# A change to a kernel

A Trainium2 kernel in raw Bass. Each change is traced through the code before it is run; then its result is given, and at the end why.

## The inputs

From the reference program:

~~~python
D_MODEL = 1024
BATCH = 1
SEQ = 128
DEPTH = 1
DEC_BATCH = 1
DEC_SEQ = 256
PAST_LEN = 128
GRID_W = 64
FOURIER_WIDTH = D_MODEL
N_FOURIER_GROUPS = 8
FOURIER_GROUP_DIM = FOURIER_WIDTH // N_FOURIER_GROUPS
N_RET_HEADS = D_MODEL // 256
RET_HEAD_DIM = 128
RET_WIDTH = N_RET_HEADS * RET_HEAD_DIM
CHUNK = 128
IN_WIDTH = FOURIER_WIDTH + 4 * RET_WIDTH + 2 * D_MODEL
N_EXPERTS = 64
N_EXPERT_GROUPS = 8
TOPK_GROUPS = 4
TOP_K = 8
EXPERT_DIM = 256
SHARED_DIM = 256
ROUTED_SCALE = 2.5
ROPE_BASE = 10000.0
EPS = 1e-6
kernel_name = 'hybrid_fnet_retention_moe_diffusion_step'
_drawn_inputs = setup_inputs
def setup_inputs(seed: int = 0) -> dict:
    key = jax.random.key(seed)
    ks = jax.random.split(key, 32)
    f32 = jnp.float32
    n = lambda i, shape, s: jax.random.normal(ks[i], shape, f32) * s
    gam = 1.0 - 2.0 ** (-5.0 - jnp.arange(N_RET_HEADS, dtype=f32))
    decay0 = jnp.log(gam) - jnp.log1p(-gam)
    st_shape = (DEC_BATCH, DEPTH, N_RET_HEADS, RET_HEAD_DIM, RET_HEAD_DIM)
    return {
        'x_prompt': n(0, (BATCH, SEQ, D_MODEL), 1.0),
        'x_sample': n(1, (DEC_BATCH, DEC_SEQ, D_MODEL), 1.0),
        'state_ret_fwd': n(2, st_shape, 0.5),
        'state_ret_bwd': n(3, st_shape, 0.5),
        'c': n(4, (DEC_BATCH, D_MODEL), 1.0),
        'c_ctx': n(5, (D_MODEL,), 1.0),
        'w_ada': n(6, (DEPTH, D_MODEL, 6 * D_MODEL), 0.5 * D_MODEL ** -0.5),
        'b_ada': n(7, (DEPTH, 6 * D_MODEL), 0.02),
        'norm1_g': 1.0 + n(8, (DEPTH, D_MODEL), 0.01),
        'norm2_g': 1.0 + n(9, (DEPTH, D_MODEL), 0.01),
        'w_in': n(10, (DEPTH, D_MODEL, IN_WIDTH), D_MODEL ** -0.5),
        'ret_decay_fwd': decay0[None] + n(11, (DEPTH, N_RET_HEADS), 0.01),
        'ret_decay_bwd': decay0[None] + n(12, (DEPTH, N_RET_HEADS), 0.01),
        'ret_gn_g': 1.0 + n(13, (DEPTH, RET_WIDTH), 0.01),
        'w_four_out': n(14, (DEPTH, FOURIER_WIDTH, D_MODEL), FOURIER_WIDTH ** -0.5),
        'w_ret_out': n(15, (DEPTH, RET_WIDTH, D_MODEL), RET_WIDTH ** -0.5),
        'w_out': n(16, (DEPTH, D_MODEL, D_MODEL), D_MODEL ** -0.5),
        'w_router': n(17, (DEPTH, D_MODEL, N_EXPERTS), D_MODEL ** -0.5),
        'router_bias': n(18, (DEPTH, N_EXPERTS), 0.01),
        'w_exp_gate': n(19, (DEPTH, N_EXPERTS, D_MODEL, EXPERT_DIM), D_MODEL ** -0.5),
        'w_exp_up': n(20, (DEPTH, N_EXPERTS, D_MODEL, EXPERT_DIM), D_MODEL ** -0.5),
        'w_exp_down': n(21, (DEPTH, N_EXPERTS, EXPERT_DIM, D_MODEL), EXPERT_DIM ** -0.5),
        'w_shared_gate': n(22, (DEPTH, D_MODEL, SHARED_DIM), D_MODEL ** -0.5),
        'w_shared_up': n(23, (DEPTH, D_MODEL, SHARED_DIM), D_MODEL ** -0.5),
        'w_shared_down': n(24, (DEPTH, SHARED_DIM, D_MODEL), SHARED_DIM ** -0.5),
        'final_norm_g': 1.0 + n(25, (D_MODEL,), 0.01),
    }
def setup_inputs(seed=0):
    import zlib
    import numpy as np
    out = dict(_drawn_inputs(seed))
    spreads = {}
    factors = {'state_ret_fwd': 5.785,
     'state_ret_bwd': 4.86,
     'norm1_g': 5.297,
     'norm2_g': 3.075,
     'ret_gn_g': 6.639,
     'final_norm_g': 5.604}
    for name, (base, spread) in spreads.items():
        noise = np.random.default_rng([zlib.crc32(name.encode()), seed]).standard_normal(out[name].shape)
        drawn = base * np.exp(spread * noise) if base else spread * noise
        out[name] = __import__('jax').numpy.asarray(drawn.astype(out[name].dtype))
    for name, factor in factors.items():
        out[name] = (out[name] * factor).astype(out[name].dtype)
    return out
~~~

## The kernel

This version passes the check below. Parts that the changes do not touch are left out, as marked.

~~~python
import numpy as np
import concourse.bass as bass
from concourse import mybir
from concourse.alu_op_type import AluOpType as ALU
from contextlib import ExitStack
F32 = mybir.dt.float32
BF16 = mybir.dt.bfloat16
I32 = mybir.dt.int32
ACT = mybir.ActivationFunctionType
AX = mybir.AxisListType
P = 128
D = 1024
KC = D // P
CTX, LAT = 128, 256
T = CTX + LAT
TT = T // P
H = 4
RW = H * P
G = 8
E = 64
EG = 8
TOPG = 4
ED = 256
SLOTS = 64
EPS = 1e-6
ROUTED_SCALE = 2.5
# ... lines 27 to 29 left out
BIG = 3.0e38
# ... lines 31 to 37 left out
def constants():
    a = np.arange
    parts = {}
# ... lines 41 to 48 left out
    parts["dft_lat"] = np.concatenate([both[0], both[1]], 1)
    nf = P // 4
    inv = np.float32(ROPE_BASE) ** (-a(nf, dtype=np.float32) / np.float32(nf))
    t = a(LAT)
    ar = (t // GRID_W).astype(np.float32)[:, None] * inv[None]
    ac = (t % GRID_W).astype(np.float32)[:, None] * inv[None]
    ang = np.concatenate([ar, ar, ac, ac], 1).astype(np.float64)
    sign = np.where((a(P) // nf) % 2 == 0, -1.0, 1.0)
    cos, sin = np.cos(ang), np.sin(ang) * sign
    parts["rope_cos"] = np.concatenate([cos[:P], cos[P:]], 1)
    parts["rope_sin"] = np.concatenate([sin[:P], sin[P:]], 1)
    parts["before"] = (a(P)[:, None] < a(P)[None]).astype(float)
    parts["slot"] = np.tile(a(SLOTS)[None], (P, 1))
    nr = T // SLOTS
    parts["tie"] = np.tile((a(EG)[None] < a(EG)[:, None]).astype(float).reshape(1, -1), (P, 1))
# ... lines 64 to 71 stand in the diff
        n += v.shape[1]
        out.append(v.astype(np.float32))
    return np.concatenate(out, 1), at
def distances():
    delta = np.arange(3 * P)[None] - P - np.arange(P)[:, None]
    return np.concatenate([np.maximum(delta, 0), np.maximum(-delta, 0)], 1).astype(np.float32)
CONST_AT = constants()[1]
NCONST = max(b for _, b in CONST_AT.values())
PIECES = (["ada2", "ada3", "ada0", "ada1"] + [f"win{i}" for i in range(6)]
          + ["win6", "four0", "win7", "four1", "win8", "win9", "ret", "ada4", "ada5", "out0", "out1",
             "ada8", "ada9", "ada6", "ada7", "ada10", "ada11", "sgu", "sd"])
PIECE_AT = {name: n for n, name in enumerate(PIECES)}
def psum_tiles():
# ... lines 85 to 91 stand in the diff
        out.extend([(f"h1T{t}0", "A"), (f"h1T{t}1", "V")])
    out.extend((f"uf{g}", "A") for g in range(G))
    for g in range(G + 1):
        if g < G:
            out.extend([(f"chan{g}a", "V"), (f"chan{g}b", "V")])
        if g > 0:
            out.append((f"pos{g - 1}", "A"))
    for n, eng in (("q", "V"), ("k", "V"), ("v", "A"), ("sw", "A")):
        out.extend((f"{n}{t}", eng) for t in range(TT))
    for t in range(TT):
        out.extend([(f"qT{t}", "A"), (f"kT{t}", "V")])
    out.extend([("state0", "A"), ("state1", "A"), ("sc_ctx", "V")])
    out.extend((f"sc_lat{h}", "V") for h in range(H))
# ... lines 105 to 113 stand in the diff
    out.extend((f"mix{n}{t}", "V") for n in range(2) for t in range(TT))
    mod("sc2")
    mod("sh2")
    mod("g2")
    for t in range(TT):
        out.extend([(f"h2T{t}0", "A"), (f"h2T{t}1", "V")])
    out.append(("logits", "A"))
    out.extend((f"sgu{t}", "V") for t in range(TT))
    out.extend([("rank", "V"), ("count", "V"), ("start", "V"), ("table", "V")])
    out.extend((f"shT{t}", "A") for t in range(TT))
    out.extend((f"sd{t}{n}", "A") for t in range(TT) for n in range(2))
    out.append(("index", "A"))
    return out
TILES = psum_tiles()
TILE_AT = {name: n for n, (name, _) in enumerate(TILES)}
TURN = {}
for _n, (_name, _eng) in enumerate(TILES):
    TURN[_name] = sum(e == _eng for _, e in TILES[:_n + 1])
# ... lines 132 to 137 left out
def trunk_kernel(nc, A, outs, consts, dists):
    y_prompt, y_sample, new_f, new_b = outs
    ctx = ExitStack()
    with ctx:
        def sb(name, shape, dt=F32):
            return ctx.enter_context(nc.sbuf_tensor(name, shape, dt))
        ring = sb("ring", [P, NSLOT * EXPERT])
        C = sb("consts_sb", [P, NCONST])
        x = sb("x", [P, TT, D])
        hT = sb("hT", [P, KC, T])
        U = sb("U", [P, 3072])
        Fm = sb("Fm", [P, 3072])
        VG = sb("VG", [P, 3072])
        QK = sb("QK", [P, 3072])
        DT = sb("DT", [P, H, 3 * P])
        MB = sb("MB", [P, 1024])
        S0 = sb("S0", [P, 2, H, P])
        AB = sb("AB", [P, 2, 768])
# ... lines 156 to 162 stand in the diff
        rows_now = sb("rows_now", [P, NSLOT], I32)
        tab = sb("tab", [1, 2 * MAXOV + 1], I32)
        ps = [ctx.enter_context(nc.psum_tensor(f"bank{i}", [P, 512], F32)) for i in range(BANKS)]
        h2_rows = nc.dram_tensor("h2_rows", [ROWS, 512], F32, kind="Internal").ap()
        y_rows = nc.dram_tensor("y_rows", [ROWS, 512], F32, kind="Internal").ap()
        sems = {}
        def sem(name):
            if name not in sems:
                sems[name] = ctx.enter_context(nc.semaphore(name))
            return sems[name]
        def const(name, rows=P):
            a, b = CONST_AT[name]
            return C[0:rows, a:b]
        ident = const("ident")
        cols = const("cols")
# ... lines 178 to 184 left out
        g_nat = VG[:, 1536:3072].rearrange("p (t n) -> p t n", t=TT)
        qT = QK[:, 0:1536].rearrange("p (h t) -> p h t", h=H)
        kT = QK[:, 1536:3072].rearrange("p (h t) -> p h t", h=H)
        retT = qT
# ... lines 189 to 194 left out
        gn_col = small[:, 48:52]
        s8 = small[:, 56:136].rearrange("p (n c) -> p n c", c=8)
        hst = small[:, 136:184].rearrange("p (n c) -> p n c", c=4)
        AB1 = AB[:, :, :].rearrange("p a b -> p (a b)")
        def rows_of(buf, at):
            return buf[:, at:at + 2048].rearrange("p (c n) -> p c n", c=2)
        DTf = DT[:, :, :].rearrange("p h n -> p (h n)")
        S0f = S0[:, :, :, :].rearrange("p a h e -> p (a h e)")
        wr = DTf[:, 1024:1536].rearrange("p (k e) -> p k e", k=KC)
        dist = U[:, 2048:2816]
        slot_ov = AB[:, :, :].rearrange("p a b -> p (a b)")[:, 1024:1408]
        tmpg = S0f[:, 0:2 * T].rearrange("p (b t) -> p b t", b=2)
        M6 = S0f[:, :].bitcast(BF16)[:, 0:TT * E * 6].rearrange("p (t e n) -> p t e n", t=TT, e=E)
        state_sb = MB[:, :].rearrange("p (d h e) -> p d h e", d=2, h=H)
# ... lines 209 to 220 stand in the diff
        onehot = Fm[:, :].bitcast(BF16).rearrange("p (b c e s) -> p b c e s", b=2, c=TT, e=QUAD)
        xg = [QK[:, 0:512], QK[:, 512:1024]]
        xT = [QK[:, 1024:1536].rearrange("p (k s) -> p k s", k=4), QK[:, 1536:2048].rearrange("p (k s) -> p k s", k=4)]
        ysh = QK[:, 2048:3072]
        sg = [VG[:, 0:256], VG[:, 256:512]]
        hid = [VG[:, 512:768], VG[:, 768:1024]]
        hidT = [VG[:, 1024:1152].rearrange("p (j s) -> p j s", j=2), VG[:, 1152:1280].rearrange("p (j s) -> p j s", j=2)]
        yb = [VG[:, 1280:1792], VG[:, 1792:2304]]
        index_sb = VG[:, 2304:2688].rearrange("p (e n) -> p e n", n=6)
        ov_sb = VG[:, 2688:3072].rearrange("p (e n) -> p e n", n=6)
        s_silu = AB1[:, 0:256]
        s_hid = [AB1[:, 256:512], AB1[:, 512:768], AB1[:, 768:1024]]
        s_hidT = AB1[:, 1024:1280].rearrange("p (j t) -> p j t", j=2)
        fin_g = AB1[:, 0:1024]
        R = DTf.rearrange("p (n c e) -> p n c e", n=8, c=TT)
        r_score, r_bias, r_mask, r_rep, r_sel, r_w, r_rank, r_x = [R[:, n, :, :] for n in range(8)]
        rbf = sb("rbf", [E, 3 * MAXOV], BF16)
        ov_m6 = sb("ov_m6", [P, TT, 6], BF16)
# ... lines 239 to 245 stand in the diff
        w_out = A["w_out"].rearrange("o (k p) n -> (o p) k n", p=P)
        w_ret = A["w_ret_out"].rearrange("o (k p) n -> (o p) k n", p=P)
        w_sg = A["w_shared_gate"].rearrange("o (p k) n -> (o p) k n", p=P)
        w_su = A["w_shared_up"].rearrange("o (p k) n -> (o p) k n", p=P)
        w_sd = A["w_shared_down"].rearrange("o (p k) n -> (o p) k n", p=P)
        w_eg = A["w_exp_gate"].rearrange("o e (p k) f -> (o e p) (k f)", p=P)
        w_eu = A["w_exp_up"].rearrange("o e (p k) f -> (o e p) (k f)", p=P)
        w_ed = A["w_exp_down"].rearrange("o e (p j) d -> (o e p) (j d)", p=P)
        b_ada = A["b_ada"]
# ... lines 255 to 257 left out
        def piece_landed(eng, name, parts=1):
# ... lines 259 to 269 left out
        def emptied(eng, name):
            eng.wait_ge(sem(f"emptied_{TILES[TILE_AT[name]][1]}"), TURN[name])
        def computed(eng, name):
            eng.wait_ge(sem("tile_done"), TILE_AT[name] + 1)
        for name in ("tile_done", "emptied_A", "emptied_V"):
# ... lines 275 to 287 left out
        def _(sp):
            for n, name in enumerate(PIECES):
# ... lines 290 to 305 left out
                elif name == "ret":
                    sp.dma_start(piece(name).rearrange("p (k n) -> p k n", k=H), w_ret).then_inc(landed, 16)
# ... lines 308 to 342 left out
        def scatter_add(pool, s):
            stand_alone(pool, "pool_passed")
            pool.indirect_dma_start(y_rows, bass.IndirectOffsetOnAxis(rows_now[:, s:s + 1], 0), yb[s % 2], None,
                                    bounds_check=ROWS - 1, compute_op=ALU.add).then_inc(sem("scattered"), 16)
        @block.gpsimd
        def _(pool):
            pool.dma_start(C[:, :], consts).then_inc(sem("consts_in"), 16)
            pool.dma_start(cond[:, 0, :], A["c_ctx"].rearrange("(p k) -> p k", p=P)).then_inc(sem("cond_in"), 16)
            pool.dma_start(cond[:, 1, :], A["c"].rearrange("o (p k) -> (o p) k", p=P)).then_inc(sem("cond_in"), 16)
            def bias_rows(name):
                i, _, bias, gain, _ = SECTION[name]
# ... lines 354 to 360 stand in the diff
            pool.dma_start(x[:, 1:3, :], A["x_sample"][0, :, :].rearrange("(t p) d -> p t d", p=P)).then_inc(sem("x_in"), 16)
            pool.dma_start(dist, dists).then_inc(sem("dist_in"), 16)
            pool.dma_start(dec[:, 0:4], A["ret_decay_fwd"][0:1, :].broadcast_to([P, H])).then_inc(sem("decay_in"), 16)
            pool.dma_start(dec[:, 4:8], A["ret_decay_bwd"][0:1, :].broadcast_to([P, H])).then_inc(sem("decay_in"), 16)
            pool.dma_start(S0[:, 0, :, :], A["state_ret_fwd"][0, 0].rearrange("h d e -> d h e")).then_inc(sem("state_in"), 16)
            pool.dma_start(S0[:, 1, :, :], A["state_ret_bwd"][0, 0].rearrange("h d e -> d h e")).then_inc(sem("state_in"), 16)
            pool.dma_start(gn_col, A["ret_gn_g"].rearrange("o (h p) -> (o p) h", p=P), allow_slow_non_contiguous=True).then_inc(sem("gn_in"), 16)
            pool.dma_start(bias_row[:, :], A["router_bias"][0:1, :].broadcast_to([P, E])).then_inc(sem("router_in"), 16)
            nc.gpsimd.memset(AB1[:, 0:512], 0.0).then_inc(sem("zeros"), 1)
            pool.wait_ge(sem("zeros"), 1)
            pool.dma_start(h2_rows[2 * T:ROWS, :], AB1[:, 0:512]).then_inc(sem("pads_written"), 16)
            pool.dma_start(y_rows[2 * T:ROWS, :], AB1[:, 0:512]).then_inc(sem("pads_written"), 16)
            pool.wait_ge(sem("pads_written"), 32)
            emptied(pool, "state1")
# ... lines 375 to 380 left out
            pool.dma_start(wr, A["w_router"].rearrange("o (p k) e -> (o p) k e", p=P)).then_inc(sem("router_in"), 16)
# ... lines 382 to 394 left out
            pool.dma_start(fin_g, A["final_norm_g"].rearrange("(o n) -> o n", o=1).broadcast_to([P, D])).then_inc(sem("fin_in"), 16)
# ... lines 396 to 433 left out
        def _(pe):
            mm = nc.tensor.matmul
            turn = [0]
            def bank(name):
                n = TILE_AT[name]
                assert n == turn[0], (name, TILES[turn[0]])
                turn[0] += 1
                if n >= BANKS:
                    before, eng = TILES[n - BANKS]
                    pe.wait_ge(sem(f"emptied_{eng}"), TURN[before])
                return ps[n % BANKS]
            def done(ins):
                ins.then_inc(sem("tile_done"), 1)
            def section(name):
                i, row, _, _, _ = SECTION[name]
                for j in range(2):
                    w = piece(f"ada{i + j}").rearrange("p (k n) -> p k n", k=KC)
# ... lines 451 to 457 stand in the diff
                else:
                    pe.wait_ge(sem(f"{name}_row"), 2)
# ... lines 460 to 468 stand in the diff
                for t in range(TT):
                    pe.wait_ge(sem(f"h{n}_ready"), t + 1)
                    for half in range(2):
                        o = bank(f"h{n}T{t}{half}")
                        for k in range(4):
                            kk = half * 4 + k
                            ins = nc.tensor.transpose(o[:, k * P:(k + 1) * P], HN[n][t][:, kk * P:(kk + 1) * P], ident)
                        done(ins)
            transposed(1)
            emptied(pe, "h1T20")
            emptied(pe, "h1T21")
            def features(tile, w, m, rhs, kc):
                o = bank(tile)
                for k in range(kc):
                    ins = mm(o[:, 0:T], w[:, k, m * P:(m + 1) * P], rhs[:, k, :], start=(k == 0), stop=(k == kc - 1))
# ... lines 484 to 546 left out
            o = bank("o0")
            for h in range(H):
                ins = mm(o[:, h * P:(h + 1) * P], sc_sb[:, 4, h * P:(h + 1) * P], v_nat[:, 0, h * P:(h + 1) * P], start=True, stop=True)
            done(ins)
            pe.wait_ge(sem("state_in"), 32)
            for t in (1, 2):
                o = bank(f"o{t}")
                for h in range(H):
                    emptied(pe, f"sc_lat{h}")
                    for j in range(2):
                        ins = mm(o[:, h * P:(h + 1) * P], sc_sb[:, h, j * LAT + (t - 1) * P:j * LAT + t * P],
                                 v_nat[:, 1 + j, h * P:(h + 1) * P], start=(j == 0), stop=(j == 1))
                done(ins)
                for d, name in ((0, "cross_f"), (1, "cross_b")):
                    o = bank(f"{name}{t}")
# ... lines 562 to 573 stand in the diff
                if m % 4 == 0:
                    piece_landed(pe, f"win{6 + i}")
# ... lines 576 to 581 stand in the diff
                if m % 4 == 0:
                    piece_landed(pe, f"win{8 + i}")
                if m == 0:
                    piece_landed(pe, "ret")
                features(f"gr{m}", piece(f"win{8 + i}").rearrange("p (k n) -> p k n", k=KC), m % 4, hT, KC)
                features(f"ro{m}", piece("ret").rearrange("p (k n) -> p k n", k=H), m, retT, H)
            section("g1")
            pe.wait_ge(sem("merged"), KC)
            for n in range(2):
                w = piece(f"out{n}").rearrange("p (k n) -> p k n", k=KC)
                piece_landed(pe, f"out{n}")
                for t in range(TT):
                    o = bank(f"mix{n}{t}")
                    for k in range(KC):
                        ins = mm(o[:, :], mergedT[:, k, t * P:(t + 1) * P], w[:, k, :], start=(k == 0), stop=(k == KC - 1))
# ... lines 597 to 682 left out
            def gate_up(b, s, uses):
                par = s % 2
                wg, wu, _ = expert(s)
# ... lines 686 to 702 left out
            def down(b, s, uses):
                par = s % 2
                _, _, wd = expert(s)
# ... lines 706 to 739 left out
        def _(act):
            chain = [0]
            turns = [0]
            def link(ins):
                chain[0] += 1
                ins.then_inc(sem("act_chain"), 1)
                act.wait_ge(sem("act_chain"), chain[0])
            def tile(name):
                act.wait_ge(sem("tile_done"), TILE_AT[name] + 1)
                return ps[TILE_AT[name] % BANKS]
            def emptied_by(ins, name):
                assert TURN[name] == turns[0] + 1, name
                turns[0] += 1
                ins.then_inc(sem("emptied_A"), 1)
            def spread(name):
                rows = SECTION[name][4]
                for c in range(2):
                    for j in range(2):
                        n = f"{name}_row{c}{j}"
# ... lines 759 to 765 stand in the diff
                    act.wait_ge(sem("ssq1"), t)
                nc.scalar.activation(junk[1], x[:, t, :], ACT.Square, accum_out=ssq[:, t:t + 1]).then_inc(sem("ssq1"), 1)
            act.wait_ge(sem("dec_abs"), 1)
            nc.scalar.activation(s8[:, 1, :], s8[:, 0, :], ACT.Exp, scale=-1.0).then_inc(sem("dec_exp"), 1)
            act.wait_ge(sem("dec_u"), 1)
            nc.scalar.activation(s8[:, 3, :], s8[:, 2, :], ACT.Ln).then_inc(sem("dec_ln"), 1)
            act.wait_ge(sem("dec_args"), 1)
            nc.scalar.activation(DTf, DTf, ACT.Exp).then_inc(sem("decays"), 1)
# ... lines 774 to 780 stand in the diff
                    name = f"h{n}T{t}0"
                    o = tile(name)
                    emptied_by(nc.scalar.copy(hT[:, 0:4, t * P:(t + 1) * P], o[:, :].rearrange("p (k t) -> p k t", k=4)), name)
            hT_half(1)
            for g in range(G):
                name = f"uf{g}"
                o = tile(name)
                emptied_by(nc.scalar.copy(uT[:, g, :], o[:, 0:T]), name)
            for g in range(G):
                name = f"pos{g}"
                o = tile(name)
                emptied_by(nc.scalar.copy(fmixT[:, g, :], o[:, 0:T]), name)
            for t in range(TT):
                o = tile(f"v{t}")
                emptied_by(nc.scalar.copy(v_nat[:, t, :], o[:, :]), f"v{t}")
            for t in range(TT):
                o = tile(f"sw{t}")
                emptied_by(nc.scalar.activation(g_nat[:, t, :], o[:, :], ACT.Silu), f"sw{t}")
            for t in range(TT):
                o = tile(f"qT{t}")
                emptied_by(nc.scalar.mul(qT[:, :, t * P:(t + 1) * P], o[:, :].rearrange("p (h t) -> p h t", h=H), float(P) ** -0.5), f"qT{t}")
            for d in range(2):
                o = tile(f"state{d}")
                emptied_by(nc.scalar.copy(state_sb[:, d, :, :], o[:, :].rearrange("p (h e) -> p h e", h=H)), f"state{d}")
# ... lines 805 to 807 left out
            for kind in ("gf", "gr"):
                for m in range(KC):
                    n = m + (KC if kind == "gr" else 0)
                    if n >= 2:
                        emptied(act, f"{'fo' if n - 2 < KC else 'ro'}{(n - 2) % KC}")
# ... lines 813 to 819 stand in the diff
                act.wait_ge(sem("x1_ready"), t + 1)
                if t:
                    act.wait_ge(sem("ssq2"), t)
                nc.scalar.activation(junk[2], x[:, t, :], ACT.Square, accum_out=ssq[:, t:t + 1]).then_inc(sem("ssq2"), 1)
            act.wait_ge(sem("var2"), 1)
# ... lines 825 to 827 left out
            emptied_by(nc.scalar.activation(r_score, o[:, 0:TT * E].rearrange("p (t e) -> p t e", t=TT), ACT.Sigmoid), "logits")
            for t in range(TT):
                o = tile(f"sgu{t}")
                if t:
                    emptied(act, f"sgu{t - 1}")
                nc.scalar.activation(s_silu, o[:, 0:ED], ACT.Silu).then_inc(sem("ssilu_ready"), 1)
# ... lines 834 to 846 left out
            def silu(b, par):
# ... lines 848 to 850 left out
                nc.scalar.activation(sg[par][SLOTS:P, :], ps[par][0:SLOTS, 0:ED], ACT.Silu).then_inc(sem("silu_ready"), 1)
            def outputs(b, par):
# ... lines 853 to 855 left out
                nc.scalar.activation(yb[par], ps[2 + par][:, :], ACT.Copy, scale=column(cw, b)).then_inc(sem("y_ready"), 1)
# ... lines 857 to 880 left out
        def _(dve):
            v = nc.vector
            chain = [0]
            turns = [0]
            def link(ins):
                chain[0] += 1
                ins.then_inc(sem("vec_chain"), 1)
                dve.wait_ge(sem("vec_chain"), chain[0])
            def tile(name):
                dve.wait_ge(sem("tile_done"), TILE_AT[name] + 1)
                return ps[TILE_AT[name] % BANKS]
            def emptied_by(ins, name):
                assert TURN[name] == turns[0] + 1, name
# ... lines 894 to 910 stand in the diff
            dve.wait_ge(sem("dec_exp"), 1)
            v.tensor_scalar(s8[:, 2, :], s8[:, 1, :], 1.0, None, ALU.add).then_inc(sem("dec_u"), 1)
            dve.wait_ge(sem("dec_u"), 1)
            link(v.tensor_scalar(s8[:, 4, :], s8[:, 2, :], -1.0, None, ALU.add))
            link(v.tensor_scalar(s8[:, 5, :], s8[:, 4, :], 0.0, None, ALU.is_equal))
            link(v.tensor_tensor(s8[:, 4, :], s8[:, 4, :], s8[:, 5, :], ALU.add))
            link(v.reciprocal(s8[:, 6, :], s8[:, 4, :]))
# ... lines 918 to 921 left out
            link(v.tensor_tensor(s8[:, 7, :], s8[:, 7, :], s8[:, 5, :], ALU.add))
# ... lines 923 to 926 left out
            for h in range(H):
                link(v.tensor_scalar(DT[:, h, :], dist[:, 0:3 * P], lg[:, h:h + 1], None, ALU.mult))
                link(v.scalar_tensor_tensor(DT[:, h, :], dist[:, 3 * P:6 * P], lg[:, H + h:H + h + 1], DT[:, h, :], ALU.mult, ALU.add))
            for c in range(6):
                d = 0 if c in (0, 1, 4) else H
                ins = v.tensor_scalar(pw[:, c, :], lg[:, d:d + H], cols[:, c:c + 1], None, ALU.mult)
# ... lines 933 to 935 left out
            v.tensor_copy(cbf[:, 0, :], const("before")).then_inc(sem("cbf_ready"), 1)
            v.memset(cbf[:, 1, :], 1.0).then_inc(sem("cbf_ready"), 1)
            v.tensor_copy(cbf[:, 2, :], cols[:, 8:9].broadcast_to([P, P])).then_inc(sem("cbf_ready"), 1)
            dve.wait_ge(sem("ssq1"), TT)
            v.tensor_scalar(rstd, ssq, 1.0 / D, EPS, ALU.mult, ALU.add).then_inc(sem("var1"), 1)
# ... lines 941 to 946 stand in the diff
                    link(v.scalar_tensor_tensor(work[:, :], x[:, t, :], rstd[:, t:t + 1], rs[:, c, :], ALU.mult, ALU.mult))
                    v.tensor_tensor(HN[n][t].rearrange("p (k q) -> p k q", k=KC), work[:, :].rearrange("p (q k) -> p k q", k=KC),
                                    rh[:, c, :].rearrange("p (q k) -> p k q", k=KC), ALU.add).then_inc(sem(f"h{n}_ready"), 1)
                    dve.wait_ge(sem(f"h{n}_ready"), t + 1)
            def hT_half(n):
                for t in range(TT):
                    name = f"h{n}T{t}1"
                    o = tile(name)
                    ins = v.tensor_copy(hT[:, 4:8, t * P:(t + 1) * P], o[:, :].rearrange("p (k t) -> p k t", k=4))
                    emptied_by(ins, name)
            section("sc1")
            section("sh1")
            dve.wait_ge(sem("emptied_A"), TURN["sh1_row11"])
            modulate(1, "sc1", "sh1")
# ... lines 961 to 965 left out
                    dve.wait_ge(sem("tile_done"), TILE_AT[f"pos{g - 2}"] + 1)
# ... lines 967 to 970 left out
            for name, nat in (("q", q_nat), ("k", k_nat)):
                for t in range(TT):
# ... lines 973 to 987 left out
                    dve.wait_ge(sem("emptied_V"), turns[0])
                    v.tensor_tensor(nat[:, t, :], work[:, 0:512], work[:, 512:1024], ALU.add).then_inc(sem(f"{name}_rotated"), 1)
# ... lines 990 to 994 left out
            for d in range(2):
                v.tensor_tensor(kw[:, d, :].rearrange("p (h n) -> p h n", h=H), k_nat[:, 0, :].rearrange("p (h n) -> p h n", h=H),
                                pw[:, 4 + d, :].unsqueeze(2).broadcast_to([P, H, P]), ALU.mult).then_inc(sem("kw_ready"), 1)
# ... lines 998 to 1005 left out
            hn = lambda a: a.rearrange("p (h n) -> p h n", h=H)
            spread4 = lambda a: a.unsqueeze(2).broadcast_to([P, H, P])
            for t in range(TT):
# ... lines 1009 to 1011 left out
                dve.wait_ge(sem("emptied_V"), turns[0])
                if t:
                    for d, name in ((0, "cross_f"), (1, "cross_b")):
                        o = tile(f"{name}{t}")
                        ins = v.tensor_tensor(hn(sq), hn(o[:, :]), spread4(pw[:, 2 * d + t - 1, :]), ALU.mult)
                        emptied_by(ins, f"{name}{t}")
                        dve.wait_ge(sem("emptied_V"), turns[0])
                        link(v.tensor_tensor(ow, ow, sq, ALU.add))
                mean, var, rs = hst[:, 3 * t, :], hst[:, 3 * t + 1, :], hst[:, 3 * t + 2, :]
                link(v.tensor_reduce(mean, hn(ow), AX.X, ALU.add))
                link(v.tensor_scalar(mean, mean, 1.0 / P, None, ALU.mult))
                link(v.tensor_tensor(hn(ow), hn(ow), spread4(mean), ALU.subtract))
                link(v.tensor_tensor(sq, ow, ow, ALU.mult))
                link(v.tensor_reduce(var, hn(sq), AX.X, ALU.add))
                v.tensor_scalar(var, var, 1.0 / P, EPS, ALU.mult, ALU.add).then_inc(sem("head_var"), 1)
                dve.wait_ge(sem("head_std"), t + 1)
                link(v.reciprocal(rs, var))
                link(v.tensor_tensor(hn(ow), hn(ow), spread4(rs), ALU.mult))
                if t == 0:
# ... lines 1031 to 1045 stand in the diff
                ins = v.tensor_tensor(work[:, 0:T], o[:, 0:T], tmpg[:, m % 2, :], ALU.mult)
                emptied_by(ins, f"ro{m}")
                dve.wait_ge(sem("emptied_V"), turns[0])
                v.tensor_tensor(mergedT[:, m, :], mergedT[:, m, :], work[:, 0:T], ALU.add).then_inc(sem("merged"), 1)
                dve.wait_ge(sem("merged"), m + 1)
            section("g1")
            dve.wait_ge(sem("emptied_A"), TURN["g1_row11"])
            for n in range(2):
                for t in range(TT):
                    cut = slice(n * 512, (n + 1) * 512)
                    o = tile(f"mix{n}{t}")
                    ins = v.tensor_tensor(work[:, 0:512], o[:, :], SECTION["g1"][4][:, 0 if t == 0 else 1, cut], ALU.mult)
                    emptied_by(ins, f"mix{n}{t}")
                    dve.wait_ge(sem("emptied_V"), turns[0])
# ... lines 1060 to 1065 left out
            section("sc2")
            section("sh2")
            section("g2")
            dve.wait_ge(sem("ssq2"), TT)
            v.tensor_scalar(rstd, ssq, 1.0 / D, EPS, ALU.mult, ALU.add).then_inc(sem("var2"), 1)
            dve.wait_ge(sem("std2"), 1)
            link(v.reciprocal(rstd, rstd))
            dve.wait_ge(sem("emptied_A"), TURN["g2_row11"])
            modulate(2, "sc2", "sh2")
# ... lines 1075 to 1115 stand in the diff
                link(v.memset(M6[:, t, :, 0], float(P * (t - TT))))
            link(v.tensor_copy(M6[:, :, :, 3], r_w))
            link(v.tensor_tensor(r_x, r_w, M6[:, :, :, 3], ALU.subtract))
            link(v.tensor_copy(M6[:, :, :, 4], r_x))
            link(v.tensor_tensor(r_x, r_x, M6[:, :, :, 4], ALU.subtract))
            v.tensor_copy(M6[:, :, :, 5], r_x).then_inc(sem("m6_ready"), 1)
            for t in range(TT):
# ... lines 1123 to 1125 left out
                emptied_by(ins, f"sgu{t}")
            o = tile("rank")
            ins = v.scalar_tensor_tensor(r_rank, o[:, 0:TT * E].rearrange("p (t e) -> p t e", t=TT), 1.0, r_sel, ALU.add, ALU.mult)
            emptied_by(ins, "rank")
            dve.wait_ge(sem("emptied_V"), turns[0])
# ... lines 1131 to 1134 left out
            dve.wait_ge(sem("emptied_V"), turns[0])
# ... lines 1136 to 1140 left out
            dve.wait_ge(sem("emptied_V"), turns[0])
            link(v.tensor_tensor(en, st, nb, ALU.add))
            slot64 = const("slot", E)
            ge, mine, rnd = rg[0:E, 272:336], rg[0:E, 336:400], rg[0:E, 400:464]
# ... lines 1145 to 1148 left out
            v.tensor_tensor(rbf[0:E, 2 * MAXOV:3 * MAXOV], rnd, mine, ALU.mult).then_inc(sem("blocks_ready"), 1)
# ... lines 1150 to 1153 left out
            dve.wait_ge(sem("emptied_V"), turns[0])
            v.tensor_copy(tab[0:1, 2 * MAXOV:2 * MAXOV + 1], rg[0:1, 260:261]).then_inc(sem("table_ready"), 1)
# ... lines 1156 to 1165 left out
            def rows_and_weights(src, at, n, done):
# ... lines 1167 to 1171 left out
                v.tensor_tensor(cw[:, at:at + n], a, src[:, :, 5], ALU.add).then_inc(sem(done), 1)
                dve.wait_ge(sem(done), 1)
            dve.wait_ge(sem("emptied_A"), TURN["index"])
# ... lines 1175 to 1182 left out
            with dve.If(n2 > 0):
                with dve.Fori(0, n2 * 2) as i:
                    e = dve.value_load(tab[0:1, bass.ds(i, 1)], min_val=0, max_val=E - 1)
                    r = dve.value_load(tab[0:1, bass.ds(i + MAXOV, 1)], min_val=0, max_val=T // SLOTS - 1)
                    for t in range(TT):
                        v.tensor_copy(ov_m6[:, t, :], M6[:, t, bass.ds(e, 1), :].rearrange("p o n -> p (o n)")).then_inc(sem("ov_step"), 1)
                        v.tensor_scalar(onehot[:, 0, t, 0, :], slot_ov[:, bass.ds(r * SLOTS, SLOTS)], r_rank[:, t, bass.ds(e, 1)], None, ALU.is_equal).then_inc(sem("ov_step"), 1)
# ... lines 1190 to 1199 left out
            def hidden(b, par):
# ... lines 1201 to 1203 left out
                v.tensor_tensor(hid[par][SLOTS:P, :], sg[par][SLOTS:P, :], ps[par][SLOTS:P, 0:ED], ALU.mult).then_inc(sem("hid_ready"), 1)
            def hidden_T(b, par):
# ... lines 1206 to 1208 left out
                v.tensor_copy(hidT[par], ps[6 + par][:, 0:2 * SLOTS].rearrange("p (j s) -> p j s", j=2)).then_inc(sem("hidT_ready"), 1)
# ... lines 1210 to 1232 left out
            for t in range(TT):
                dve.wait_ge(sem(f"y_in{t}"), 16)
                link(v.tensor_tensor(work[:, :], yv[:, t * D:(t + 1) * D], SECTION["g2"][4][:, 0 if t == 0 else 1, :], ALU.mult))
                v.tensor_tensor(x[:, t, :], x[:, t, :], work[:, :], ALU.add).then_inc(sem("x2_ready"), 1)
                dve.wait_ge(sem("x2_ready"), t + 1)
            for t in range(TT):
                dve.wait_ge(sem("ssq3"), t + 1)
                v.tensor_scalar(rstd[:, t:t + 1], ssq[:, t:t + 1], 1.0 / D, EPS, ALU.mult, ALU.add).then_inc(sem("var3"), 1)
# ... lines 1241 to 1266 left out
~~~

## The check

Each version is built for the chip and then run in the instruction-level simulator with its race detector on. The run must end, and the outputs must be finite and agree with the reference within bounds. A version can fail by a data race, a semaphore race, a deadlock, NaN or inf, wrong values, a read of memory that it has not written, or a refusal by the build. The simulator fills memory that was never written with NaN and refuses most reads of bytes that still belong to an earlier tile. The race detector takes semaphore waits and drains, with what follows from them, as order. Queue order serves between TensorE's matmuls and transposes, except in the row-tile case below; on another engine it does not order a compute instruction's write after an earlier compute instruction's read, whatever the distance. It also counts as data races, when nothing orders them, two engines on one PSUM bank and 32-partition quadrant, reads included; two matmuls from different row tiles of one tiling mode into one bank and quadrant; and two Pool instructions in which different Q7 cores both read or both write the same 16 partitions, the cores being counted from each operand's start partition. A wait on an engine's compute instruction covers its earlier compute instructions. Most reads of SBUF or PSUM bytes last written under another tensor's name are refused, padding included.

## Change 1, to the kernel above

~~~diff
--- before.py
+++ after.py
@@ -64,8 +64,8 @@
     parts["over"] = np.tile((SLOTS * a(1, nr))[None], (P, 1))
     p = a(P)
     cols = [p + 1, p + 1 + P, LAT - p, LAT - P - p, CTX - 1 - p, p,
-            2 * T + p, p // SLOTS - p, p]
-    parts["cols"] = np.stack(cols, 1)
+            2 * T + p, p // SLOTS - p, p, p % 32 == 0, p % 32 == 1]
+    parts["cols"] = np.stack([np.asarray(c, float) for c in cols], 1)
     at, out, n = {}, [], 0
     for k, v in parts.items():
         at[k] = (n, n + v.shape[1])
@@ -85,7 +85,7 @@
     out = []
     def mod(name):
         out.extend((f"{name}{j}", "V") for j in range(2))
-        out.extend((f"{name}_row{c}{j}", "A") for c in range(2) for j in range(2))
+        out.extend((f"{name}_row{c}{j}", "V" if name.startswith("sc") else "A") for c in range(2) for j in range(2))
     mod("sc1")
     mod("sh1")
     for t in range(TT):
@@ -105,9 +105,9 @@
     out.append(("o0", "V"))
     for t in (1, 2):
         out.extend([(f"o{t}", "V"), (f"cross_f{t}", "V"), (f"cross_b{t}", "V")])
-    out.extend((f"retT{t}", "V") for t in range(TT))
     for m in range(KC):
         out.extend([(f"gf{m}", "A"), (f"fo{m}", "V")])
+    out.extend((f"retT{t}", "V") for t in range(TT))
     for m in range(KC):
         out.extend([(f"gr{m}", "A"), (f"ro{m}", "V")])
     mod("g1")
@@ -156,7 +156,7 @@
         work = sb("work", [P, 1024])
         small = sb("small", [P, 256])
         cond = sb("cond", [P, 2, KC])
-        condr = sb("condr", [P, KC, 2])
+        condr = sb("condr", [P, KC, 32])
         cbf = sb("cbf", [P, 3, P], BF16)
         idx = sb("idx", [P, E + MAXOV], I32)
         cw = sb("cw", [P, E + MAXOV])
@@ -209,12 +209,12 @@
         shT_sb = MB[:, 0:768].rearrange("p (t j q) -> p t j q", t=TT, j=2)
         junk = {1: VG[:, 2048:3072], 2: VG[:, 2048:3072], 3: Fm[:, 0:1024]}
         SECTION = {
-            "sc1": (2, QK[0:2, 0:1024], QK[0:2, 1024:2048], QK[0:2, 2048:3072], rows_of(Fm, 0)),
-            "sh1": (0, U[0:2, 0:1024], U[0:2, 1024:2048], None, rows_of(VG, 0)),
-            "g1": (4, AB1[0:2, 0:1024], VG[0:2, 2048:3072], None, rows_of(VG, 0)),
-            "sc2": (8, AB1[0:2, 0:1024], QK[0:2, 2048:3072], Fm[0:2, 2048:3072], rows_of(Fm, 0)),
-            "sh2": (6, U[0:2, 2048:3072], DTf[0:2, 0:1024], None, rows_of(QK, 0)),
-            "g2": (10, S0f[0:2, :], AB1[0:2, 0:1024], None, rows_of(U, 0)),
+            "sc1": (2, QK[:, 0:1024], QK[0:2, 1024:2048], QK[:, 2048:3072], rows_of(Fm, 0)),
+            "sh1": (0, U[:, 0:1024], U[0:2, 1024:2048], None, rows_of(VG, 0)),
+            "g1": (4, AB1[:, 0:1024], VG[0:2, 2048:3072], None, rows_of(VG, 0)),
+            "sc2": (8, AB1[:, 0:1024], QK[0:2, 2048:3072], Fm[:, 2048:3072], rows_of(Fm, 0)),
+            "sh2": (6, U[:, 2048:3072], DTf[0:2, 0:1024], None, rows_of(QK, 0)),
+            "g2": (10, S0f[:, :], AB1[0:2, 0:1024], None, rows_of(U, 0)),
         }
         HN = {1: [Fm[:, 2048:3072], VG[:, 2048:3072], U[:, 2048:3072]],
               2: [VG[:, 0:1024], VG[:, 1024:2048], VG[:, 2048:3072]]}
@@ -239,7 +239,7 @@
         OVB = 0
         sel_bf = sb("sel_bf", [P, TT, E], BF16)
         bias_row = sb("bias_row", [P, E])
-        rg = work[:, 0:512]
+        rg = work[:, :]
         w_ada = A["w_ada"].rearrange("o (p k) n -> (o p) k n", p=P)
         w_in = A["w_in"].rearrange("o (p k) n -> (o p) k n", p=P)
         w_four = A["w_four_out"].rearrange("o (k p) n -> (o p) k n", p=P)
@@ -354,7 +354,7 @@
                 pool.dma_start(bias, b_ada[0:1, i * 512:i * 512 + D].broadcast_to([2, D])).then_inc(sem(f"{name}_bias_in"), 16)
                 if gain is not None:
                     g = A["norm1_g"] if name == "sc1" else A["norm2_g"]
-                    pool.dma_start(gain, g[0:1, :].broadcast_to([2, D])).then_inc(sem(f"{name}_bias_in"), 16)
+                    pool.dma_start(gain, g[0:1, :].broadcast_to([P, D])).then_inc(sem(f"{name}_bias_in"), 16)
             bias_rows("sc1")
             bias_rows("sh1")
             pool.dma_start(x[:, 0, :], A["x_prompt"][0, :, :]).then_inc(sem("x_in"), 16)
@@ -451,7 +451,8 @@
                     o = bank(f"{name}{j}")
                     piece_landed(pe, f"ada{i + j}")
                     for k in range(KC):
-                        ins = mm(o[0:2, :], condr[:, k, :], w[:, k, :], start=(k == 0), stop=(k == KC - 1))
+                        q = k % 4 * 32
+                        ins = mm(o[q:q + 32, :], condr[:, k, :], w[:, k, :], start=(k < 4), stop=(k >= KC - 4))
                     done(ins)
                 if SECTION[name][3] is None:
                     emptied(pe, f"{name}1")
@@ -460,9 +461,9 @@
                 for c in range(2):
                     for j in range(2):
                         o = bank(f"{name}_row{c}{j}")
-                        done(mm(o[:, :], ident[0:2, c:c + 1].broadcast_to([2, P]), row[:, j * 512:(j + 1) * 512], start=True, stop=True))
+                        done(mm(o[:, :], cols[:, 9 + c:10 + c].broadcast_to([P, P]), row[:, j * 512:(j + 1) * 512], start=True, stop=True))
             pe.wait_ge(sem("consts_in"), 16)
-            pe.wait_ge(sem("cond_ready"), 1)
+            pe.wait_ge(sem("cond_ready"), 2)
             section("sc1")
             section("sh1")
             def transposed(n):
@@ -562,12 +563,6 @@
                     for h in range(H):
                         ins = mm(o[:, h * P:(h + 1) * P], qT[:, h, t * P:(t + 1) * P], S0[:, d, h, :], start=True, stop=True)
                     done(ins)
-            for t in range(TT):
-                pe.wait_ge(sem("ret_ready"), t + 1)
-                o = bank(f"retT{t}")
-                for h in range(H):
-                    ins = nc.tensor.transpose(o[:, h * P:(h + 1) * P], g_nat[:, t, h * P:(h + 1) * P], ident)
-                done(ins)
             emptied(pe, "pos7")
             for m in range(KC):
                 i = m // 4
@@ -576,6 +571,12 @@
                     piece_landed(pe, f"four{i}")
                 features(f"gf{m}", piece(f"win{6 + i}").rearrange("p (k n) -> p k n", k=KC), m % 4, hT, KC)
                 features(f"fo{m}", piece(f"four{i}").rearrange("p (k n) -> p k n", k=KC), m % 4, fmixT, G)
+            for t in range(TT):
+                pe.wait_ge(sem("ret_ready"), t + 1)
+                o = bank(f"retT{t}")
+                for h in range(H):
+                    ins = nc.tensor.transpose(o[:, h * P:(h + 1) * P], g_nat[:, t, h * P:(h + 1) * P], ident)
+                done(ins)
             emptied(pe, "retT2")
             for m in range(KC):
                 i = m // 4
@@ -759,7 +760,8 @@
                         o = tile(n)
                         emptied_by(nc.scalar.copy(rows[:, c, j * 512:(j + 1) * 512], o[:, :]), n)
             act.wait_ge(sem("cond_in"), 32)
-            nc.scalar.activation(condr[:, :, :].rearrange("p k c -> p c k"), cond[:, :, :], ACT.Silu).then_inc(sem("cond_ready"), 1)
+            for c in range(2):
+                nc.scalar.activation(condr[:, :, c::2], cond[:, c, :].unsqueeze(2).broadcast_to([P, KC, 16]), ACT.Silu).then_inc(sem("cond_ready"), 1)
             act.wait_ge(sem("x_in"), 32)
             for t in range(TT):
                 if t:
@@ -774,7 +776,6 @@
             nc.scalar.activation(pw, pw, ACT.Exp).then_inc(sem("decays"), 1)
             act.wait_ge(sem("var1"), 1)
             nc.scalar.activation(rstd, rstd, ACT.Sqrt).then_inc(sem("std1"), 1)
-            spread("sc1")
             spread("sh1")
             def hT_half(n):
                 for t in range(TT):
@@ -813,7 +814,6 @@
                     o = tile(f"{kind}{m}")
                     emptied_by(nc.scalar.activation(tmpg[:, m % 2, :], o[:, 0:T], ACT.Sigmoid), f"{kind}{m}")
             spread("g1")
-            spread("sc2")
             spread("sh2")
             spread("g2")
             for t in range(TT):
@@ -894,17 +894,21 @@
                 turns[0] += 1
                 ins.then_inc(sem("emptied_V"), 1)
             def section(name):
-                _, row, bias, gain, _ = SECTION[name]
+                _, row, bias, gain, rows = SECTION[name]
                 for j in range(2):
                     cut = slice(j * 512, (j + 1) * 512)
+                    o = tile(f"{name}{j}")
+                    emptied_by(v.tensor_copy(row[:, cut], o[:, :]), f"{name}{j}")
+                    dve.wait_ge(sem("emptied_V"), turns[0])
                     if j == 0:
                         dve.wait_ge(sem(f"{name}_bias_in"), 16 if gain is None else 32)
-                    o = tile(f"{name}{j}")
-                    ins = v.tensor_tensor(row[:, cut], o[0:2, :], bias[:, cut], ALU.add)
-                    emptied_by(ins, f"{name}{j}")
-                    dve.wait_ge(sem("emptied_V"), turns[0])
-                    if gain is not None:
-                        v.scalar_tensor_tensor(row[:, cut], row[:, cut], 1.0, gain[:, cut], ALU.add, ALU.mult).then_inc(sem(f"{name}_row"), 1)
+                    v.tensor_tensor(row[0:2, cut], row[0:2, cut], bias[:, cut], ALU.add).then_inc(sem(f"{name}_row"), 1)
+                if gain is not None:
+                    for c in range(2):
+                        for j in range(2):
+                            cut = slice(j * 512, (j + 1) * 512)
+                            o = tile(f"{name}_row{c}{j}")
+                            emptied_by(v.scalar_tensor_tensor(rows[:, c, cut], o[:, :], 1.0, gain[:, cut], ALU.add, ALU.mult), f"{name}_row{c}{j}")
             dve.wait_ge(sem("decay_in"), 32)
             link(v.tensor_scalar(s8[:, 1, :], dec, -1.0, None, ALU.mult))
             v.tensor_tensor(s8[:, 0, :], dec, s8[:, 1, :], ALU.max).then_inc(sem("dec_abs"), 1)
@@ -941,6 +945,7 @@
             dve.wait_ge(sem("std1"), 1)
             link(v.reciprocal(rstd, rstd))
             def modulate(n, scale, shift):
+                dve.wait_ge(sem("emptied_V"), TURN[f"{scale}_row11"])
                 rs, rh = SECTION[scale][4], SECTION[shift][4]
                 for t in range(TT):
                     c = 0 if t == 0 else 1
@@ -1031,15 +1036,15 @@
                     emptied(dve, "sw2")
                 v.tensor_tensor(g_nat[:, t, :], g_nat[:, t, :], ow, ALU.mult).then_inc(sem("ret_ready"), 1)
                 dve.wait_ge(sem("ret_ready"), t + 1)
-            dve.wait_ge(sem("gn_in"), 16)
-            for t in range(TT):
-                o = tile(f"retT{t}")
-                emptied_by(v.tensor_tensor(retT[:, :, t * P:(t + 1) * P], hn(o[:, :]), spread4(gn_col), ALU.mult), f"retT{t}")
             for m in range(KC):
                 o = tile(f"fo{m}")
                 dve.wait_ge(sem("emptied_A"), TURN[f"gf{m}"])
                 ins = v.tensor_tensor(mergedT[:, m, :], o[:, 0:T], tmpg[:, m % 2, :], ALU.mult)
                 emptied_by(ins, f"fo{m}")
+            dve.wait_ge(sem("gn_in"), 16)
+            for t in range(TT):
+                o = tile(f"retT{t}")
+                emptied_by(v.tensor_tensor(retT[:, :, t * P:(t + 1) * P], hn(o[:, :]), spread4(gn_col), ALU.mult), f"retT{t}")
             for m in range(KC):
                 o = tile(f"ro{m}")
                 dve.wait_ge(sem("emptied_A"), TURN[f"gr{m}"])
@@ -1075,41 +1080,46 @@
             hT_half(2)
             dve.wait_ge(sem("emptied_A"), TURN["logits"])
             dve.wait_ge(sem("router_in"), 32)
-            for t in range(TT):
-                link(v.tensor_tensor(r_bias[:, t, :], r_score[:, t, :], bias_row[:, :], ALU.add))
-                m8 = rg[:, 0:64].rearrange("p (g n) -> p g n", g=EG)
+            link(v.tensor_tensor(r_bias, r_score, bias_row[:, :].unsqueeze(1).broadcast_to([P, TT, E]), ALU.add))
+            m8 = rg[:, 0:192].rearrange("p (t g n) -> p t g n", t=TT, g=EG)
+            for t in range(TT):
                 for g in range(EG):
-                    link(v.max(m8[:, g, :], r_bias[:, t, g * 8:(g + 1) * 8]))
-                gs = rg[:, 64:72]
-                link(v.tensor_tensor(gs, m8[:, :, 0], m8[:, :, 1], ALU.add))
-                mine = gs.unsqueeze(2).broadcast_to([P, EG, EG])
-                other = gs.unsqueeze(1).broadcast_to([P, EG, EG])
-                gt = rg[:, 128:192].rearrange("p (a b) -> p a b", a=EG)
-                eq = rg[:, 192:256].rearrange("p (a b) -> p a b", a=EG)
-                link(v.tensor_tensor(gt, other, mine, ALU.is_gt))
-                link(v.tensor_tensor(eq, other, mine, ALU.is_equal))
-                link(v.tensor_tensor(eq, eq, const("tie").rearrange("p (a b) -> p a b", a=EG), ALU.mult))
-                link(v.tensor_tensor(gt, gt, eq, ALU.add))
-                gr = rg[:, 72:80]
-                link(v.tensor_reduce(gr, gt, AX.X, ALU.add))
-                gm = rg[:, 80:88]
-                link(v.tensor_scalar(gm, gr, float(TOPG), None, ALU.is_lt))
-                gp = rg[:, 88:96]
-                link(v.tensor_scalar(gp, gm, BIG, -BIG, ALU.mult, ALU.add))
-                g3 = lambda a: a.rearrange("p (g n) -> p g n", g=EG)
-                over8 = lambda a: a.unsqueeze(2).broadcast_to([P, EG, 8])
-                link(v.tensor_tensor(g3(r_mask[:, t, :]), g3(r_bias[:, t, :]), over8(gm), ALU.mult))
-                link(v.tensor_tensor(g3(r_mask[:, t, :]), g3(r_mask[:, t, :]), over8(gp), ALU.add))
-                top = rg[:, 96:104]
-                link(v.max(top, r_mask[:, t, :]))
-                link(v.match_replace(r_rep[:, t, :], top, r_mask[:, t, :], BIG))
-                link(v.tensor_scalar(r_sel[:, t, :], r_rep[:, t, :], BIG, None, ALU.is_equal))
-                link(v.tensor_tensor(r_w[:, t, :], r_score[:, t, :], r_sel[:, t, :], ALU.mult))
-                ws = rg[:, 104:105]
-                link(v.tensor_reduce(ws, r_w[:, t, :], AX.X, ALU.add))
-                link(v.reciprocal(rg[:, 105:106], ws))
-                link(v.tensor_scalar(r_w[:, t, :], r_w[:, t, :], rg[:, 105:106], ROUTED_SCALE, ALU.mult, ALU.mult))
+                    ins = v.max(m8[:, t, g, :], r_bias[:, t, g * 8:(g + 1) * 8])
+            link(ins)
+            gs = rg[:, 192:216].rearrange("p (t g) -> p t g", t=TT)
+            link(v.tensor_tensor(gs, m8[:, :, :, 0], m8[:, :, :, 1], ALU.add))
+            mine = gs.unsqueeze(3).broadcast_to([P, TT, EG, EG])
+            other = gs.unsqueeze(2).broadcast_to([P, TT, EG, EG])
+            gt = rg[:, 256:448].rearrange("p (t a b) -> p t a b", t=TT, a=EG)
+            eq = rg[:, 512:704].rearrange("p (t a b) -> p t a b", t=TT, a=EG)
+            v.tensor_tensor(gt, other, mine, ALU.is_gt)
+            link(v.tensor_tensor(eq, other, mine, ALU.is_equal))
+            link(v.tensor_tensor(eq, eq, const("tie").rearrange("p (a b) -> p a b", a=EG).unsqueeze(1).broadcast_to([P, TT, EG, EG]), ALU.mult))
+            link(v.tensor_tensor(gt, gt, eq, ALU.add))
+            gr = rg[:, 216:240].rearrange("p (t g) -> p t g", t=TT)
+            link(v.tensor_reduce(gr, gt, AX.X, ALU.add))
+            gm = rg[:, 448:472].rearrange("p (t g) -> p t g", t=TT)
+            link(v.tensor_scalar(gm, gr, float(TOPG), None, ALU.is_lt))
+            gp = rg[:, 472:496].rearrange("p (t g) -> p t g", t=TT)
+            v.tensor_scalar(gp, gm, BIG, -BIG, ALU.mult, ALU.add)
+            g4 = lambda a: a.rearrange("p t (g n) -> p t g n", g=EG)
+            over8 = lambda a: a.unsqueeze(3).broadcast_to([P, TT, EG, 8])
+            link(v.tensor_tensor(g4(r_mask), g4(r_bias), over8(gm), ALU.mult))
+            link(v.tensor_tensor(g4(r_mask), g4(r_mask), over8(gp), ALU.add))
+            top = rg[:, 704:728].rearrange("p (t n) -> p t n", t=TT)
+            for t in range(TT):
+                ins = v.max(top[:, t, :], r_mask[:, t, :])
+            link(ins)
+            for t in range(TT):
+                ins = v.match_replace(r_rep[:, t, :], top[:, t, :], r_mask[:, t, :], BIG)
+            link(ins)
+            link(v.tensor_scalar(r_sel, r_rep, BIG, None, ALU.is_equal))
             v.tensor_copy(sel_bf[:, :, :], r_sel).then_inc(sem("sel_ready"), 1)
+            link(v.tensor_tensor(r_w, r_score, r_sel, ALU.mult))
+            ws = rg[:, 728:731]
+            link(v.tensor_reduce(ws, r_w, AX.X, ALU.add))
+            link(v.reciprocal(rg[:, 732:735], ws))
+            link(v.scalar_tensor_tensor(r_w, r_w, ROUTED_SCALE, rg[:, 732:735].unsqueeze(2).broadcast_to([P, TT, E]), ALU.mult, ALU.mult))
             link(v.tensor_copy(M6[:, :, :, 1], cols[:, 8:9].unsqueeze(1).broadcast_to([P, TT, E])))
             link(v.memset(M6[:, :, :, 2], 1.0))
             for t in range(TT):
~~~

### Trace

1. The diff, hunk by hunk.
- `cols` gains columns 9 and 10 (`p % 32 == 0`, `p % 32 == 1`).
- `mod`: the four row tiles of names starting with `sc` are emptied by V instead of A.
- Tile list: `retT0..2` moves behind the `gf`/`fo` tiles.
- `condr` grows to [P, KC, 32].
- `SECTION`: row and gain operands grow from 2 to 128 partitions. Bias operands stay `[0:2]`.
- `rg` becomes all of `work`.
- Pool: the gain DMA broadcasts to P partitions.
- PE `section`: 32-column matmuls into `o[q:q + 32, :]`; row tiles come from `cols[:, 9 + c:10 + c]`; `cond_ready` is awaited at 2.
- PE: the `retT` transposes move behind the `gf`/`fo` loop.
- ACT: two Silu instructions fill `condr`; `spread("sc1")` and `spread("sc2")` go.
- DVE `section`: copy, then bias add, then for gained sections the row tiles.
- `modulate` gains a wait. The DVE `retT` loop moves behind `fo`. The router is batched over `t`.

2. `condr` and the column tiles. `condr[:, :, c::2]` writes 16 columns for c=0 (even) and 16 for c=1 (odd), so all 32 are written. `pe.wait_ge(sem("cond_ready"), 2)` covers both instructions. For k=0, q=0 with start; k=3, q=96 with start; k=4, q=0 accumulates; k=7, q=96 stops. Does the start of k=1 clear the partial sum of k=0? The Trainium skill's PSUM page limits the clear to one bank times the quadrants written, and each q is its own quadrant. All contractions use 128 rows, so these are column tiles and not different row tiles. Partitions 0 to 127 are all written. Closed by `start=(k < 4)`.

3. The row arithmetic. Row q+i holds condition i%2 summed over k=q/32 and k=q/32+4. Column 9 picks partitions 0, 32, 64, 96 and column 10 picks 1, 33, 65, 97, so the four partial sums add up. The bias enters only at partitions 0 and 1, once per condition. The value is right provided the bias is in the row when PE reads it.

4. DVE order for `sc1`. For j=0: the copy from `sc10` raises `emptied_V` to 1, DVE waits for it, then the add raises `sc1_row` to 1. For j=1: the copy raises `emptied_V` to 2, and the add raises `sc1_row` to 2. PE has a gain here, so it runs `pe.wait_ge(sem(f"{name}_row"), 2)`, which stands behind both adds. DVE then empties `sc1_row00..11` as turns 3 to 6, and `TURN` agrees under the new `mod`. The operands of `scalar_tensor_tensor` are one PSUM tile and one SBUF tile, which is legal. This section is sound.

5. DVE order for `sh1`, gain None. The copies of `sh10` and `sh11` carry `emptied_V` 7 and 8. The add is now a separate later instruction:
`v.tensor_tensor(row[0:2, cut], row[0:2, cut], bias[:, cut], ALU.add).then_inc(sem(f"{name}_row"), 1)`.
PE, unchanged, takes the other branch: `if SECTION[name][3] is None:` / `emptied(pe, f"{name}1")`, that is, `emptied_V` at 8. Before the change that increment rode on the add itself. Is the add still covered?
The j=0 add stands before the `sh11` copy on DVE, so a wait on that copy covers it. The j=1 add comes after the copy: DVE waits for `emptied_V` 8 and then issues the add on `U[0:2, 512:1024]`. PE is released by the same value 8.

6. Could another wait on PE order the j=1 add before the read? The reads of that half are `sh1_row01` and `sh1_row11`, with `row[:, 512:1024]` over 128 partitions, including 0 and 1. Tile numbers: `sc10` 0, `sc11` 1, `sc1_row` 2 to 5, `sh10` 6, `sh11` 7, `sh1_row00` 8, `sh1_row01` 9, `sh1_row10` 10, `sh1_row11` 11. The `bank` call waits only for the emptying of an earlier tile, n - BANKS. For `sh1_row01` that is tile 8 at the latest, an `emptied_A` event of the row tile just before it. ACT empties that tile on `tile_done` alone, so this does not go through the DVE add. No printed PE line waits for `sh1_row` when the gain is None. PE's read and DVE's write of `U[0:2, 512:1024]` are therefore unordered.

7. The same in `g1`, `sh2` and `g2`: all have gain None and the same pair of lines. The j=1 half of `AB1`, `U[:, 2048:3072]` and `S0f` is exposed in turn. The `sc2` section is sound as in step 4.

8. The moved `retT` block. PE now transposes `g_nat` after `gf`/`fo`, while DVE writes `mergedT` in the `fo` loop. Does `mergedT` lie over `g_nat` in `VG`? Its definition is left out. The `g1` rows are `VG[:, 0:2048]` and are read in the `mix` loop while PE still reads `mergedT`, which speaks against it. DVE's emptying order `fo` then `retT` matches the tile list. The pool's wait before the `g1` bias DMA into `VG[0:2, 2048:3072]` is left out too, so nothing is concluded there.

9. The wider rows and gains. Each buffer was already claimed on partitions 0 and 1 at the same point. The full-width row is written by `v.tensor_copy(row[:, cut], o[:, :])` over all 128 partitions before PE reads it, and the gain DMA fills all P partitions. Fresh bytes are not read unwritten.

10. `modulate` reads `rs`, which DVE wrote. The new `dve.wait_ge(sem("emptied_V"), TURN[f"{scale}_row11"])` orders that read. ACT no longer touches the `sc` rows, and its turn asserts follow `sh1`, then the `h1T` tiles.

11. The batched router. The 24 `v.max` calls write disjoint groups, and `link(ins)` on the last covers the earlier ones. `gt` is unlinked but the `eq` link after it covers it; `gp` is covered by the link of the `r_mask` multiply. Offsets: m8 0:192, gs 192:216, gr 216:240, gt 256:448, gm 448:472, gp 472:496, eq 512:704, top 704:728, ws 728:731, reciprocal 732:735. They are disjoint and inside 1024. `r_w` is linked before the reduce. Nothing fails here.

12. Weighing. The missing order in `sh1` occurs on every schedule, at the second section of the program, before any doubtful left-out line matters. The detector should see the DVE bias add on `U[0:2, 512:1024]` against the PE read for `sh1_row01`, with only the copy's `emptied_V` between them. A stale bias value would be a consequence of the same fault. The forecast is a data race.

Verdict before the run: it fails with a data race (chance of passing: 3 in 100).

### Result

The version failed with a data race.

~~~text
RaceCondition: Single-core race (core 0)
READ(U) without proper synchronization with prior op WRITE(U) which is DVE instruction #44, but this READ is only synchronized with DVE instructions through #43.
Prior Instruction I-3183 : DVE TensorTensor wait:S[emptied_V]>=8 out=[dt.float32@U_set+512:[[3072, 2], [1, 512]]] in=[dt.float32@U_set+512:[[3072, 2], [1, 512]], dt.float32@U_set+1536:[[3072, 2], [1, 512]]] op=AluOpType.add  update:S[sh1_row]++1
Current Instruction I-649 :  PE Matmult wait:S[emptied_V]>=2 out=[dt.float32@bank1_set:[[512, 128], [1, 512]]] in=[dt.float32@U_set+512:[[3072, 128], [1, 512]], dt.float32@consts_sb_set+2446:[[2448, 128], [0, 128]]] start_tensor_calc=True stop_tensor_calc=True tile_size=(128, 128) tile_position=(0, 0)  update:S[tile_done]++1
~~~

## Trying a fix

Steps 5 and 6 found this fault. DVE instruction #44, I-3183, is the j=1 bias add on `U_set+512`; it raises `sh1_row`, while PE's `sh1_row01` matmul, I-649, is covered only through #43, the copy. Step 7 names `g1`, `sh2` and `g2`, cured by the same wait on `_row` at 2.

~~~diff
--- before.py
+++ after.py
@@ -455,8 +455,5 @@
                         ins = mm(o[q:q + 32, :], condr[:, k, :], w[:, k, :], start=(k < 4), stop=(k >= KC - 4))
                     done(ins)
-                if SECTION[name][3] is None:
-                    emptied(pe, f"{name}1")
-                else:
-                    pe.wait_ge(sem(f"{name}_row"), 2)
+                pe.wait_ge(sem(f"{name}_row"), 2)
                 for c in range(2):
                     for j in range(2):
~~~

Every section raises its own `_row` semaphore once per half, so the count of 2 is reached in all six and no deadlock arises. DVE waits for the copy's `emptied_V` before the second add, so the old order remains implied and the bias is added before PE reads. The remaining risk is a later fault hidden by this one, likely in the left-out Pool waits around the moved `retT` tiles or the wider rows. A pass is more likely than not. Chance of passing: 77 in 100.

The patched version passed the check.

The run confirms that waiting for both adds closes the race in this check, where no later fault shows; the patched version was not run on a chip. The patch cures the fault and keeps all of the change. It gives up only the release of PE at the copy, which was the fault itself. The one line also serves `g1`, `sh2` and `g2`, so no other place is left to mend; no run tested those sections alone.

## Why change 1 failed

The deciding rule is the message's: a wait on a compute instruction's increment covers that instruction and the earlier compute instructions of its engine, not a later one. In the first kernel the add was the instruction passed to `emptied_by`, so PE's wait through `emptied` covered it. The Trainium skill's overview calls unsynchronised concurrent access between engines a real hazard, so a chip could read the row without its bias; not run.

The trace in hindsight. The forecast was right, and by the true cause. Step 5 decided it: PE and the j=1 add are both released by `emptied_V` 8.

Step 6 gives a bound, not the event awaited, in "For `sh1_row01` that is tile 8 at the latest, an `emptied_A` event". `bank` waits for tile n - BANKS; with 8 banks, tile 9 waits for tile 1, `sc11`, which is `emptied_V` at 2, as I-649 prints. The conclusion stands, since that event also precedes the add.

Step 7 named the same fault in `g1`, `sh2` and `g2`. Step 8 rested on the left-out definition of `mergedT` and a left-out Pool wait. The pass of the patched version settles the doubts of step 8 for this check.

To carry over. When one instruction is split in two, see which half keeps the semaphore increment, and check every wait on it that must also cover the other half: it does so only if that half comes earlier on the same engine or is ordered before the increment in another way.
